# A change to a kernel

A Trainium2 kernel in Tile. Each change is traced through the code before it is run; then its result is given, and at the end why.

## The inputs

From the reference program:

~~~python
D_MODEL = 1024
BATCH = 1
SEQ = 256
DEPTH = 2
HEAD_DIM = 64
Q_BLOCK = 128
ROPE_THETA = 10000.0
EPS = 1e-6
NSA_HEADS = 8
NSA_KV_GROUPS = 2
NSA_CMP_LEN = 32
NSA_CMP_STRIDE = 16
NSA_CMP_HIDDEN = 128
NSA_SEL_LEN = 64
NSA_SEL_TOPK = 16
NSA_WINDOW = 512
FORCE_SCORE = 1e9
NSA_WIDTH = NSA_HEADS * HEAD_DIM
NSA_KV_WIDTH = NSA_KV_GROUPS * HEAD_DIM
FOX_HEADS = 8
FOX_WIDTH = FOX_HEADS * HEAD_DIM
MEM_LEN = 256
MEM_HEADS = 4
MEM_HEAD_DIM = 128
MEM_WIDTH = MEM_HEADS * MEM_HEAD_DIM
N_BRANCH = 3
IN_SPLITS = (NSA_WIDTH, 6 * NSA_KV_WIDTH, 3 * NSA_HEADS, NSA_WIDTH,
             3 * FOX_WIDTH, FOX_HEADS, FOX_WIDTH,
             MEM_WIDTH, MEM_WIDTH,
             N_BRANCH * D_MODEL)
IN_WIDTH = sum(IN_SPLITS)
kernel_name = 'hybrid_nsa_fox_memory_block'
_drawn_inputs = setup_inputs
def setup_inputs(seed: int = 0) -> dict:
    key = jax.random.key(seed)
    ks = jax.random.split(key, 24)
    f32 = jnp.float32
    L = DEPTH
    def nrm(k, shape, scale):
        return jax.random.normal(k, shape, f32) * scale
    def gain(k, shape):
        return 1.0 + 0.05 * jax.random.normal(k, shape, f32)
    cmp_in = NSA_CMP_LEN * HEAD_DIM
    return {
        'x': nrm(ks[0], (BATCH, SEQ, D_MODEL), 1.0),
        'mem': nrm(ks[1], (BATCH, MEM_LEN, D_MODEL), 1.0),
        'norm_g': gain(ks[2], (L, D_MODEL)),
        'mem_norm_g': gain(ks[3], (L, D_MODEL)),
        'w_in': nrm(ks[4], (L, D_MODEL, IN_WIDTH), D_MODEL ** -0.5),
        'nsa_q_norm': gain(ks[5], (L, HEAD_DIM)),
        'nsa_k_norm': gain(ks[6], (L, 3, HEAD_DIM)),
        'cmp_pe_k': nrm(ks[7], (L, NSA_CMP_LEN, HEAD_DIM), 0.1),
        'cmp_w1_k': nrm(ks[8], (L, cmp_in, NSA_CMP_HIDDEN), cmp_in ** -0.5),
        'cmp_w2_k': nrm(ks[9], (L, NSA_CMP_HIDDEN, HEAD_DIM), NSA_CMP_HIDDEN ** -0.5),
        'cmp_pe_v': nrm(ks[10], (L, NSA_CMP_LEN, HEAD_DIM), 0.1),
        'cmp_w1_v': nrm(ks[11], (L, cmp_in, NSA_CMP_HIDDEN), cmp_in ** -0.5),
        'cmp_w2_v': nrm(ks[12], (L, NSA_CMP_HIDDEN, HEAD_DIM), NSA_CMP_HIDDEN ** -0.5),
        'fox_q_norm': gain(ks[13], (L, HEAD_DIM)),
        'fox_k_norm': gain(ks[14], (L, HEAD_DIM)),
        'fox_f_bias': jax.random.uniform(ks[15], (L, FOX_HEADS), f32, 1.0, 4.0),
        'mem_q_norm': gain(ks[16], (L, MEM_HEAD_DIM)),
        'mem_k_norm': gain(ks[17], (L, MEM_HEAD_DIM)),
        'w_mem_kv': nrm(ks[18], (L, D_MODEL, 2 * MEM_WIDTH), D_MODEL ** -0.5),
        'w_branch_a': nrm(ks[19], (L, NSA_WIDTH, D_MODEL), NSA_WIDTH ** -0.5),
        'w_branch_b': nrm(ks[20], (L, FOX_WIDTH, D_MODEL), FOX_WIDTH ** -0.5),
        'w_branch_m': nrm(ks[21], (L, MEM_WIDTH, D_MODEL), MEM_WIDTH ** -0.5),
        'w_out': nrm(ks[22], (L, D_MODEL, D_MODEL), D_MODEL ** -0.5),
    }
def setup_inputs(seed=0):
    import zlib
    import numpy as np
    out = dict(_drawn_inputs(seed))
    spreads = {}
    factors = {'norm_g': 3.022,
     'mem_norm_g': 8.0,
     'nsa_q_norm': 8.0,
     'nsa_k_norm': 8.0,
     'cmp_pe_k': 8.0,
     'cmp_pe_v': 4.378,
     'fox_q_norm': 8.0,
     'fox_k_norm': 8.0,
     'mem_q_norm': 8.0,
     'mem_k_norm': 8.0}
    for name, (base, spread) in spreads.items():
        noise = np.random.default_rng([zlib.crc32(name.encode()), seed]).standard_normal(out[name].shape)
        drawn = base * np.exp(spread * noise) if base else spread * noise
        out[name] = __import__('jax').numpy.asarray(drawn.astype(out[name].dtype))
    for name, factor in factors.items():
        out[name] = (out[name] * factor).astype(out[name].dtype)
    return out
~~~

## The kernel

This version passes the check below. Parts that the changes do not touch are left out, as marked.

~~~python
from contextlib import ExitStack
import numpy as np
import concourse.bass as bass
import concourse.tile as tile
from concourse import mybir
from concourse._compat import with_exitstack
F32 = mybir.dt.float32
F32R = mybir.dt.float32r
BF16 = mybir.dt.bfloat16
AF = mybir.ActivationFunctionType
ALU = mybir.AluOpType
AXX = mybir.AxisListType.X
D = 1024
T = 256
NT = 2
NEG = -1e30
EPS = 1e-6
C_Q, C_K1, C_K2, C_SA = 0, 512, 1024, 1304
C_FQ, C_FK, C_FV, C_F, C_SB = 1816, 2328, 2840, 3352, 3360
C_MQ, C_SM, C_MG = 3872, 4384, 4896
def shape_constants():
# ... lines 22 to 27 left out
    ident = np.eye(128, dtype=np.float32)
    p = np.arange(128)
    ntri = -(p[:, None] <= p[None, :]).astype(np.float32)
    even = (p[:, None] == 2 * np.arange(64)[None, :]).astype(np.float32)
    odd = (p[:, None] == 2 * np.arange(64)[None, :] + 1).astype(np.float32)
# ... lines 33 to 41 stand in the diff
    cm = np.where(p[None, :] <= p[:, None], 0.0, NEG).astype(np.float32)
    cstb = np.concatenate([ident, cm], 1).astype(ml_dtypes.bfloat16)
# ... lines 44 to 49 stand in the diff
    sb = ctx.enter_context(tc.tile_pool(name="sb", bufs=1))
    ps = ctx.enter_context(tc.tile_pool(name="ps", bufs=1, space=bass.MemoryType.PSUM))
    def S(shape, tag, bufs=1, dt=F32):
        return sb.tile(shape, dt, tag=tag, name=tag, bufs=bufs)
    def bank(tag, bufs):
# ... lines 55 to 61 stand in the diff
    def stream():
        def mkv(l):
            return split_rows(I["w_mem_kv"][l], 0, 512) + split_rows(I["w_mem_kv"][l], 512, 512)
        out = mkv(0)
        for l in range(2):
# ... lines 67 to 83 stand in the diff
                out += mkv(1)
# ... lines 85 to 96 stand in the diff
            v, n = raw.rearrange("p (k f) -> p k f", k=2), sum(c.shape[1] for c in spec)
        c0 = 0
        for c in spec:
            nc.sync.dma_start(v[:, :, c0:c0 + c.shape[1]], c.rearrange("(k p) f -> p k f", p=128))
            c0 += c.shape[1]
        loaded.append((v, n))
    def split_w():
        if len(parts) == len(W):
            return
        v, n = loaded[len(parts)]
# ... lines 107 to 112 stand in the diff
    used = [0]
    def next_w():
        q = used[0]
        used[0] += 1
        while len(parts) < min(q + 1 + LEAD, len(W)):
            while len(loaded) < min(len(parts) + RAW, len(W)) and len(loaded) <= len(parts):
                load_w()
            split_w()
        return parts[q]
    clock = [0]
    conts, units, pipe = [], [], [None, None]
    def later(d, fn):
        conts.append((clock[0] + d, fn))
    def tick():
        clock[0] += 1
        t_, p_ = pipe
        pipe[1], pipe[0] = t_, None
        if t_:
            t_.transpose()
        if p_:
            p_.product()
        if units:
            u_ = units.pop(0)
            u_.scores()
            pipe[0] = u_
        due = [c for c in conts if c[0] <= clock[0]]
        conts[:] = [c for c in conts if c[0] > clock[0]]
        for _, fn in due:
            fn()
    done_ = set()
    def mark(k):
        done_.add(k)
    def need(k):
        for _ in range(60):
# ... lines 147 to 150 left out
    def gemm_steps(act, pp, g, last, consume):
        hi, lo = act[:2]
        wh, wl, n = next_w()
        for t in range(NT):
            ts = slice(t * 128, (t + 1) * 128)
            o_ = pp[t][:, :n]
            for k in range(2):
                kg = g * 2 + k
# ... lines 159 to 164 left out
    def gemm(act, kk, consume, between=None):
        pp = [pmm(), pmm()]
        for g in range(kk // 2):
            gemm_steps(act, pp, g, g == kk // 2 - 1, consume)
            if between:
                between(g)
    cst = S([128, cst_d.shape[1]], "cst")
# ... lines 172 to 181 stand in the diff
    load_w()
    load_w()
    off = [0]
    def take(n):
        off[0] += n
        return cst[:, off[0] - n:off[0]]
    ident = take(128)
    cos = take(128).rearrange("p (t d) -> p t d", t=2)
    sin = take(128).rearrange("p (t d) -> p t d", t=2)
    ntri = take(128)
    sel = [take(64), take(64)]
    cmask = take(30).rearrange("p (t n) -> p t n", t=2)
# ... lines 194 to 201 stand in the diff
        evq[0] += 1
        if evq[0] % 2:
            nc.scalar.activation(dst, src, AF.Copy)
        else:
            nc.vector.tensor_copy(dst, src)
    def b3(ap, nh, w):
        return ap[:, :, None].to_broadcast([ap.shape[0], nh, w])
    def heads(p, n):
        return p.rearrange("p (h d) -> p h d", h=n)
    def rstd_of(ss, width, tag, scale=1.0):
# ... lines 212 to 218 left out
    def ss_heads(src, nh, w, scale=1.0):
        sq = T2()[:, :nh * w]
        ss = S([128, 8], "ss", bufs=6)[:, :nh]
        nc.scalar.activation(sq, src, AF.Square, scale=scale)
        nc.vector.tensor_reduce(ss, heads(sq, nh), axis=AXX, op=ALU.add)
# ... lines 224 to 235 stand in the diff
        for k in range(4):
            nc.tensor.transpose(q[:, k * 128:(k + 1) * 128], src[:, k * 128:(k + 1) * 128], ident)
        ts = slice(t * 128, (t + 1) * 128)
        split_evac(hi[:, k0:k0 + 4, ts], lo[:, k0:k0 + 4, ts], q.rearrange("p (k t) -> p k t", k=4), scale)
    def rope(dst, src, nh, Ct, St):
        tmp = heads(T2()[:, :nh * 64], nh)
        nc.vector.tensor_tensor(dst, src, Ct, op=ALU.mult)
        nc.vector.tensor_tensor(tmp[:, :, 0:32], src[:, :, 32:64], St[:, :, 0:32], op=ALU.mult)
        nc.vector.tensor_tensor(tmp[:, :, 32:64], src[:, :, 0:32], St[:, :, 32:64], op=ALU.mult)
        nc.gpsimd.tensor_tensor(dst, dst, tmp, op=ALU.add)
# ... lines 246 to 253 stand in the diff
        mT = act_pair(8, "aT")
        rm = []
        for t in range(NT):
# ... lines 257 to 263 stand in the diff
                    later(1 + 2 * t + k0 // 4, f)
                else:
                    f()
# ... lines 267 to 277 left out
        if spread:
            later(5, stats)
        else:
# ... lines 281 to 289 stand in the diff
            def s1():
                kn = T2()[:, :512]
                nc.vector.tensor_tensor(heads(kn, 4), heads(p, 4), b3(r, 4, 128), op=ALU.mult)
                def s2():
# ... lines 294 to 304 stand in the diff
    class Out:
        def __init__(self, per_o, dv, done):
            self.per_o, self.dv, self.done, self.left = per_o, dv, done, per_o
            self.O = None
# ... lines 309 to 312 left out
    class Unit:
        def __init__(self, nk, qs, ks, vs, out, o0, causal):
            self.nk, self.qs, self.ks, self.vs, self.out, self.o0, self.causal = nk, qs, ks, vs, out, o0, causal
            self.nh = 512 // nk
        def scores(self):
            nh, nk = self.nh, self.nk
            sp = pS().rearrange("p (h k) -> p h k", h=nh)
# ... lines 320 to 328 left out
            for h in range(nh):
                nc.scalar.activation(self.P[:, h * nk:(h + 1) * nk], sp[:, h, :], AF.Exp, bias=m[:, h:h + 1])
        def transpose(self):
# ... lines 332 to 338 stand in the diff
            for h in range(self.nh):
                for kb in range(nkb):
                    b = h * nkb + kb
                    nc.tensor.matmul(O[:, self.o0 + h, :], self.PT[:, b * 128:(b + 1) * 128], self.vs[h](kb),
                                     start=(kb == 0), stop=(kb == nkb - 1))
            self.out.left -= self.nh
            if self.out.left == 0:
                self.out.done(O)
    def attn_units(t, qT, kT, V, nheads, dv, causal, done):
        nk = T if (t == 1 or not causal) else 128
        nh = 512 // nk
        per_o = 4 if dv == 64 else 2
        res = []
        for o0 in range(0, nheads, per_o):
            out = Out(per_o, dv, lambda O, o0=o0: done(o0, per_o, O))
            for h0 in range(o0, o0 + per_o, nh):
                hs = range(h0, h0 + nh)
# ... lines 356 to 361 stand in the diff
    for t in range(NT):
        nc.sync.dma_start(x[t], I["x"][0, t * 128:(t + 1) * 128, :])
    nc.sync.dma_start(cst[:, 128:], cst_d[:, 128:])
    nc.sync.dma_start(cstb, cstb_d)
    for l in range(2):
        sm = S([128, 264], "smallp")
        g4 = sm[:, 0:256].rearrange("p (a d) -> p a d", a=4)
        nc.sync.dma_start(sm[:, 0:64], bcast(I["nsa_q_norm"], 128, l * 64, 64))
# ... lines 370 to 377 stand in the diff
        nc.sync.dma_start(gcol[0:64, 0:1], col("fox_q_norm"))
        nc.sync.dma_start(gcol[0:64, 1:2], col("fox_k_norm"))
        nc.sync.dma_start(gcol[:, 2:3], col("mem_q_norm"))
# ... lines 381 to 383 left out
        for i, nm in enumerate(("k", "v")):
# ... lines 385 to 387 left out
        mg = S([128, 1], "mg")
# ... lines 389 to 403 left out
        hT = act_pair(8, "aT")
        def norm_x():
            for t in range(NT):
                xn = S([128, D], "t4", bufs=2)
                ss = S([128, 1], "ssx", bufs=4)
# ... lines 409 to 416 stand in the diff
        later(1, norm_x)
        need("mem")
# ... lines 419 to 432 stand in the diff
            def s1():
                nc.vector.tensor_tensor(kr, kr, b3(r, 2, 64), op=ALU.mult)
# ... lines 435 to 455 stand in the diff
                for t in range(NT):
                    for a in range(2):
# ... lines 458 to 460 left out
            for g in range(2):
                src = q[:, g * 128:(g + 1) * 128].rearrange("p (n c) -> p c n", c=8)
# ... lines 463 to 474 left out
        def forget():
# ... lines 476 to 494 left out
            def s2():
                cp = pT()
                nc.tensor.matmul(cp[:, 0:8], ntri, lf[:, 0, :], start=True, stop=True)
                nc.tensor.matmul(cp[:, 8:16], ntri, lf[:, 1, :], start=True, stop=False)
                nc.tensor.matmul(cp[:, 8:16], nones, lf[:, 0, :], start=False, stop=True)
# ... lines 500 to 506 stand in the diff
            rope(qr, heads(p, 8), 8, tb(Ct[:, t, 0, :], 8), tb(St[:, t, 0, :], 8))
            def s1():
                qp = T2()[:, :512].rearrange("p (j g d) -> p j g d", j=4, g=2)
                for g in range(2):
                    nc.vector.tensor_tensor(qp[:, :, g, :], qr[:, g * 4:g * 4 + 4, :], b3(r[:, g * 4:g * 4 + 4], 4, 64),
                                            op=ALU.mult)
                def s2():
# ... lines 514 to 527 stand in the diff
            def s1():
                q = pT()
                nc.tensor.transpose(q[:, 0:60], ch, ident[0:60, 0:60])
                hs = S([128, 30], "cmphs", bufs=2)
                nc.vector.tensor_reduce(hs, q[:, 0:60].rearrange("p (a n) -> p n a", a=2), axis=AXX, op=ALU.add)
                th = S([128, 30], "cmpth", bufs=2)
# ... lines 534 to 546 left out
            def key(sT):
                kp = pT()
                nc.tensor.matmul(kp[0:30, 0:64], sT, w2[:, 0, :], start=True, stop=True)
                kk = S([30, 64], "ckk")
# ... lines 551 to 555 left out
                def s4():
                    kn = S([30, 2, 64], "ckn")
                    for g in range(2):
                        nc.vector.scalar_tensor_tensor(kn[:, g, :], kk, r, g4[0:30, 1, :], op0=ALU.mult, op1=ALU.mult)
# ... lines 560 to 583 stand in the diff
                cc = half * 8 + c
                nc.tensor.matmul(hp[0:60, 0:128], Lhl[i][:, cc, 0:60], wh[:, c, :], start=(cc == 0), stop=False,
                                 skip_group_check=True)
                nc.tensor.matmul(hp[0:30, 0:128], Lhl[i][:, cc, 0:30], wl[:, c, :], start=False, stop=(cc == 15),
# ... lines 588 to 603 stand in the diff
                nc.vector.tensor_reduce(m, sm_, axis=AXX, op=ALU.max)
                nc.vector.tensor_scalar(m, m, -1e29, None, op0=ALU.max)
                nc.vector.tensor_tensor(sm_, sm_, b3(m, 8, 15), op=ALU.subtract)
                self.e = S([128, 8, 16], "ce")
                nc.gpsimd.memset(self.e, 0.0)
                nc.scalar.activation(self.e[:, :, 0:15], sm_, AF.Exp)
# ... lines 610 to 616 stand in the diff
                    nc.vector.tensor_tensor(e, e, b3(d, 8, 16), op=ALU.mult)
                norm()
            def transpose(self):
                q = pT()
                nc.tensor.transpose(q[:, 0:128], self.e.rearrange("p h n -> p (h n)"), ident)
# ... lines 622 to 644 stand in the diff
        def on_fqk(dst, is_q):
            def f(t, p):
# ... lines 647 to 665 left out
                    later(2 + t, lambda: s2(4))
                later(1, s1)
# ... lines 668 to 689 stand in the diff
                need(("o" + key, l, t))
                nc.gpsimd.tensor_tensor(os_[t], os_[t], sg[:, t, :], op=ALU.mult)
                def g():
                    to_T(res, os_[t], t, 0)
                    mark(("oT" + key, l, t))
                later(1, g)
            for t in range(NT):
                f(t)
            return res
        def simple(qT, kT_, V_, nheads, dv, causal, key):
            os_ = [S([128, 512], "o", bufs=2) for t in range(NT)]
            for t in range(NT):
                def done(h0, nh, O, t=t):
                    rd = S([128, 4], "rd", bufs=4)[:, :nh]
                    nc.vector.reciprocal(rd, O[:, :, dv])
                    nc.vector.tensor_tensor(heads(os_[t], nheads)[:, h0:h0 + nh, :], O[:, :, 0:dv], b3(rd, nh, dv),
                                            op=ALU.mult)
                    if h0 + nh == nheads:
                        mark(("o" + key, l, t))
                units.extend(attn_units(t, qT, kT_, V_, nheads, dv, causal, done))
            return os_
        def merge_gate():
            th = [S([128, NT, 512], "t4", bufs=2) for n in range(2)]
# ... lines 713 to 717 left out
        def branch(i, act, th, key):
            need(("oT" + key, l, 0))
            need(("oT" + key, l, 1))
            for n in range(2):
                def f(t, p, n=n):
                    uv, tn = u[:, t, n * 512:(n + 1) * 512], th[n][:, t]
                    if i == 0:
                        nc.vector.scalar_tensor_tensor(uv, tn, 1.0, p, op0=ALU.add, op1=ALU.mult)
                    else:
                        nc.vector.scalar_tensor_tensor(tn, tn, 1.0, p, op0=ALU.add, op1=ALU.mult)
                        nc.gpsimd.tensor_tensor(uv, uv, tn, op=ALU.add)
# ... lines 729 to 739 stand in the diff
                z = T2()[:, :512]
                nc.vector.tensor_tensor(heads(z, 4), heads(p, 4), b3(r, 4, 128), op=ALU.mult)
                def s2():
# ... lines 743 to 761 stand in the diff
        uT = act_pair(8, "aT")
        branch(2, om_, th, "m")
        pp = [[pmm() for t in range(NT)] for n in range(2)]
        def on_out(n):
            def f(t, p):
                ns = slice(n * 512, (n + 1) * 512)
                nc.vector.tensor_tensor(x[t][:, ns], p, x[t][:, ns], op=ALU.add)
                if l == 1:
                    nc.sync.dma_start(out_d[0, t * 128:(t + 1) * 128, ns], x[t][:, ns])
            return f
        for n, g in ((0, 0), (0, 1), (1, 0), (1, 1), (0, 2), (0, 3), (1, 2), (1, 3)):
            gemm_steps(uT, pp[n], g, g == 3, on_out(n))
            if l == 0 and (n, g) == (1, 1):
                mrow, gbm = mem_load()
# ... lines 776 to 800 left out
~~~

## The check

Each version is built for the chip and then run in the instruction-level simulator with its race detector on. The run must end, and the outputs must be finite and agree with the reference within bounds. A version can fail by a data race, a semaphore race, a deadlock, NaN or inf, wrong values, a read of memory that it has not written, or a refusal by the build. The simulator fills memory that was never written with NaN and refuses most reads of bytes that still belong to an earlier tile. Tile gives a tile its slot at its first write; tiles of one tag take their slots in the order in which the code first writes them, while other ready work may be reordered; a deadlock over slots is found when the kernel is built. The race detector takes semaphore waits and drains, with what follows from them, as order. Queue order serves between TensorE's matmuls and transposes, except in the row-tile case below; on another engine it does not order a compute instruction's write after an earlier compute instruction's read, whatever the distance. It also counts as data races, when nothing orders them, two engines on one PSUM bank and 32-partition quadrant, reads included; two matmuls from different row tiles of one tiling mode into one bank and quadrant; and two Pool instructions in which different Q7 cores both read or both write the same 16 partitions, the cores being counted from each operand's start partition. A wait on an engine's compute instruction covers its earlier compute instructions. Most reads of SBUF or PSUM bytes last written under another tensor's name are refused, padding included.

## Change 1, to the kernel above

~~~diff
--- before.py
+++ after.py
@@ -33,9 +33,7 @@
     t = np.arange(T).reshape(NT, 128).T
     n = np.arange(15)
     cmask = np.where(16 * n[None, None, :] + 31 <= t[:, :, None], 0.0, NEG).astype(np.float32)
-    rows = np.arange(128)
-    r, g = rows // 32, (rows // 16) % 2
-    bmask = 0.5 * ((g * 4 + r)[:, None] == np.arange(8)[None, :]).astype(np.float32)
+    bmask = 0.5 * (p[:, None] // 16 == np.arange(8)[None, :]).astype(np.float32)
     parts = [ident, cos2, sin2, ntri, even, odd, cmask, bmask]
     cst = np.concatenate([a.reshape(128, -1) for a in parts], 1).astype(np.float32)
     import ml_dtypes
@@ -44,6 +42,7 @@
     return np.ascontiguousarray(cst), np.ascontiguousarray(cstb)
 def bcast(ap, parts, offset, n):
     return bass.AP(tensor=ap.tensor, offset=ap.offset + offset, ap=[[0, parts], [1, n]])
+ZB = True
 @with_exitstack
 def hybrid_kernel(ctx: ExitStack, tc, I, cst_d, cstb_d, out_d):
     nc = tc.nc
@@ -55,7 +54,7 @@
         return lambda: ps.tile([128, 512], F32, tag=tag, name=tag, bufs=bufs)
     pmm, pS, pT, pO = bank("mm", 4), bank("S", 1), bank("T", 2), bank("O", 1)
     def T2():
-        return S([128, 520], "t2", bufs=6)
+        return S([128, 520], "t2", bufs=5)
     def split_rows(w, c0, n):
         k = w.shape[0]
         return [[w[r:r + 256, c0:c0 + n]] for r in range(0, k, 256)]
@@ -67,17 +66,21 @@
             w = I["w_in"][l]
             out += split_rows(w, C_K1, 512)
             out += [a + b for a, b in zip(split_rows(w, C_K2, 280), split_rows(w, C_F, 8))]
-            out += split_rows(w, C_Q, 512)
+            out += split_rows(w, C_Q, 512) + [a + ["grd"] for a in split_rows(w, C_SA, 512)]
             cw = [[I[f"cmp_w1_{nm}"][l][r:r + 1024, :]] for nm in ("k", "v") for r in (0, 1024)]
             for a, b in zip(split_rows(w, C_FK, 512), cw):
                 out += [a, b]
-            for c in ( C_FQ, C_FV, C_SA, C_MQ, C_SB, C_SM, C_MG, C_MG + 512):
+            for c in (C_FQ, C_FV, C_MQ, C_SB, C_SM, C_MG, C_MG + 512):
                 out += split_rows(w, c, 512)
             for i, nm in enumerate("abm"):
                 if i:
                     out += split_rows(w, C_MG + i * D, 512) + split_rows(w, C_MG + i * D + 512, 512)
                 for n in (0, 512):
-                    out += split_rows(I[f"w_branch_{nm}"][l], n, 512)
+                    wb = I[f"w_branch_{nm}"][l]
+                    if i == 0:
+                        out += [[wb[g * 256 + r:g * 256 + r + 128, n:n + 512] for g in range(2)] for r in (0, 128)]
+                    else:
+                        out += split_rows(wb, n, 512)
             o0, o1 = split_rows(I["w_out"][l], 0, 512), split_rows(I["w_out"][l], 512, 512)
             out += o0[:2] + o1[:2] + o0[2:] + o1[2:]
             if l == 0:
@@ -85,12 +88,18 @@
         return out
     W = stream()
     loaded, parts = [], []
-    RAW, LEAD, WB = 4, 1, 2
+    RAW, LEAD, WB = 3, 1, 2
     def load_w():
         if len(loaded) == len(W):
             return
-        spec = W[len(loaded)]
+        spec = [c for c in W[len(loaded)] if c != "grd"]
         raw = S([128, 1024], "wraw", bufs=RAW)
+        if spec[0].shape[0] == 128:
+            v, n = raw.rearrange("p (k f) -> p k f", k=2), 512
+            for g, c in enumerate(spec):
+                nc.sync.dma_start(v[g * 64:(g + 1) * 64], c.rearrange("(k d) f -> d k f", d=64))
+            loaded.append((v, n))
+            return
         if spec[0].shape[0] == 1024:
             v, n = raw.rearrange("p (k f) -> p k f", k=8), 128
         else:
@@ -107,6 +116,14 @@
         k = v.shape[1]
         wh = S([128, 1024], "whi", bufs=WB, dt=F32R).rearrange("p (k f) -> p k f", k=k)
         wl = S([128, 1024], "wlo", bufs=WB, dt=F32R).rearrange("p (k f) -> p k f", k=k)
+        if "grd" in W[len(parts)]:
+            for j in range(2):
+                src = v[:, j].rearrange("p (g r d) -> p g r d", g=2, r=4)
+                h_, l_ = [w_[:, j].rearrange("p (r g d) -> p g r d", g=2, r=4) for w_ in (wh, wl)]
+                nc.scalar.activation(h_, src, AF.Copy)
+                nc.vector.tensor_tensor(l_, src, h_.bitcast(F32), op=ALU.subtract)
+            parts.append((wh, wl, n))
+            return
         nc.scalar.activation(wh[:, :, :n], v[:, :, :n], AF.Copy)
         nc.vector.tensor_tensor(wl[:, :, :n], v[:, :, :n], wh[:, :, :n].bitcast(F32), op=ALU.subtract)
         parts.append((wh, wl, n))
@@ -172,10 +189,15 @@
     cstb = S([128, 256], "cstb", dt=BF16)
     identb, cmb = cstb[:, 0:128], cstb[:, 128:256]
     mrow0 = S([128, NT, D], "big")
-    gb0 = S([128, D], "gb")
-    for c in (0, 512):
+    def gain_rows(ap, offset):
+        h = [S([128, 512], tag, bufs=2) for tag in ("PTh", "PTl")]
+        for i in range(2):
+            nc.sync.dma_start(h[i], bcast(ap, 128, offset + i * 512, 512))
+        return h
+    gb0 = [S([128, 512], tag, bufs=2) for tag in ("PTh", "PTl")]
+    for i, c in enumerate((0, 512)):
         nc.sync.dma_start(mrow0[:, 0, c:c + 512], I["mem"][0, 0:128, c:c + 512])
-        nc.sync.dma_start(gb0[:, c:c + 512], bcast(I["mem_norm_g"], 128, c, 512))
+        nc.sync.dma_start(gb0[i], bcast(I["mem_norm_g"], 128, c, 512))
         if c == 0:
             nc.scalar.dma_start(cst[:, 0:128], cst_d[:, 0:128])
     nc.sync.dma_start(mrow0[:, 1], I["mem"][0, 128:256, :])
@@ -194,8 +216,7 @@
     bmask = take(8)
     mhalf = S([128, 16], "mhalf")
     nc.gpsimd.memset(mhalf, -0.5)
-    nones = S([128, 128], "nones")
-    nc.gpsimd.memset(nones, -1.0)
+    nones = ntri[:, 127:128].to_broadcast([128, 128])
     x = [S([128, D], f"x{t}") for t in range(NT)]
     evq = [0]
     def evac(dst, src):
@@ -224,12 +245,12 @@
         return ss
     def split_evac(hi, lo, src, scale=1.0):
         nc.scalar.activation(hi, src, AF.Copy, scale=scale)
-        if scale == 1.0:
+        if isinstance(scale, float) and scale == 1.0:
             nc.vector.tensor_tensor(lo, src, hi.bitcast(F32), op=ALU.subtract)
         else:
             nc.vector.scalar_tensor_tensor(lo, src, scale, hi.bitcast(F32), op0=ALU.mult, op1=ALU.subtract)
     def act_pair(kk, tag):
-        return (S([128, kk, T], tag + "h", bufs=2, dt=F32R), S([128, kk, T], tag + "l", bufs=2, dt=F32R))
+        return [S([128, kk * T], tag + hl, bufs=2, dt=F32R).rearrange("p (k t) -> p k t", k=kk) for hl in "hl"]
     def to_T(dst, src, t, k0, scale=1.0):
         hi, lo = dst[:2]
         q = pT()
@@ -246,8 +267,8 @@
     def tb(ap, nh):
         return ap[:, None, :].to_broadcast([128, nh, 64])
     def mem_load():
-        mrow, gb = S([128, NT, D], "big"), S([128, D], "gb")
-        nc.sync.dma_start(gb, bcast(I["mem_norm_g"], 128, D, D))
+        mrow = S([128, NT, D], "big")
+        gb = gain_rows(I["mem_norm_g"], D)
         nc.sync.dma_start(mrow, I["mem"][0].rearrange("(t p) d -> p t d", p=128))
         return mrow, gb
     def mem_norm(mrow, gb, spread):
@@ -257,7 +278,7 @@
             xn = S([128, D], "t4", bufs=2)
             for k0 in (0, 4):
                 ks = slice(k0 * 128, k0 * 128 + 512)
-                nc.vector.tensor_tensor(xn[:, ks], mrow[:, t, ks], gb[:, ks], op=ALU.mult)
+                nc.vector.tensor_tensor(xn[:, ks], mrow[:, t, ks], gb[k0 // 4], op=ALU.mult)
                 def f(xn=xn, t=t, k0=k0):
                     to_T(mT, xn[:, k0 * 128:k0 * 128 + 512], t, k0)
                 if spread:
@@ -281,9 +302,8 @@
             stats()
         return mT, rm
     def mem_kv(l, mT, rm):
-        KT = S([128, 4, T], "mKT")
-        V = S([128, NT, 4, 129], "mV")
-        nc.gpsimd.memset(V[:, :, :, 128:129], 2.0)
+        KT = [S([128, 4, T], f"mK{i}", dt=F32R) for i in range(2)]
+        V = [S([128, NT, 512], f"mV{i}", dt=F32R) for i in range(2)]
         def on_k(t, p):
             ss = ss_heads(p, 4, 128, scale=rm[t])
             r = rstd_of(ss, 128, "rmk", rm[t])
@@ -294,11 +314,13 @@
                     q = pT()
                     for h in range(4):
                         nc.tensor.transpose(q[:, h * 128:(h + 1) * 128], kn[:, h * 128:(h + 1) * 128], ident)
-                    evac(KT[:, :, t * 128:(t + 1) * 128], q.rearrange("p (h t) -> p h t", h=4))
+                    ts = slice(t * 128, (t + 1) * 128)
+                    split_evac(KT[0][:, :, ts], KT[1][:, :, ts], q.rearrange("p (h t) -> p h t", h=4))
                 later(1 + t, s2)
             later(1, s1)
         def on_v(t, p):
-            nc.scalar.activation(V[:, t, :, 0:128], heads(p, 4), AF.Copy, scale=rm[t])
+            nc.scalar.activation(V[0][:, t], p, AF.Copy, scale=rm[t])
+            nc.vector.scalar_tensor_tensor(V[1][:, t], p, rm[t], V[0][:, t].bitcast(F32), op0=ALU.mult, op1=ALU.subtract)
         gemm(mT, 8, on_k)
         gemm(mT, 8, on_v)
         return KT, V
@@ -332,7 +354,7 @@
             q = pT()
             for b in range(4):
                 nc.tensor.transpose(q[:, b * 128:(b + 1) * 128], self.P[:, b * 128:(b + 1) * 128], ident)
-            self.PT = S([128, 512], "PT", bufs=2)
+            self.PT = S([128, 512], "PTh", bufs=2)
             evac(self.PT, q)
         def product(self):
             O, nkb = self.out.tile(), self.nk // 128
@@ -356,6 +378,62 @@
                 res.append(Unit(nk, [lambda h=h: qT(h, t) for h in hs], [lambda h=h: kT(h, nk) for h in hs],
                                 [lambda kb, h=h: V(h, kb) for h in hs], out, h0 - o0, causal))
         return res
+    class OutT:
+        def __init__(self, n, done):
+            self.left, self.done, self.O = n, done, None
+        def add(self, cols, lhsT, rhs):
+            first = self.O is None
+            if first:
+                self.O = pO()
+            nc.tensor.matmul(self.O[:, cols], lhsT, rhs, start=first, stop=False, skip_group_check=True)
+        def close(self):
+            self.left -= 1
+            if self.left == 0:
+                self.done(self.O)
+    class UnitT:
+        def __init__(self, groups, score, gate, value, out, cols):
+            self.groups, self.score, self.gate, self.value, self.out, self.cols = groups, score, gate, value, out, cols
+        def scores(self):
+            n = self.groups
+            w = 512 // n
+            bank_ = pS()
+            self.score(bank_)
+            sp = bank_.rearrange("p (h k) -> p h k", h=n)
+            m = S([128, 4], "m", bufs=4)[:, :n]
+            nc.vector.tensor_reduce(m, sp, axis=AXX, op=ALU.max, negate=True)
+            self.P = S([128, 512], "P", bufs=2)
+            d = S([128, 4], "d", bufs=4)[:, :n]
+            for h in range(n):
+                nc.scalar.activation(self.P[:, h * w:(h + 1) * w], sp[:, h, :], AF.Exp, bias=m[:, h:h + 1],
+                                     accum_out=d[:, h:h + 1])
+            nc.vector.reciprocal(d, d)
+            if self.gate is not None:
+                g = self.gate()
+                dg = d if len(g.shape) == 2 else heads(d, g.shape[1])
+                nc.vector.tensor_tensor(dg, dg, g, op=ALU.mult)
+            P3 = heads(self.P, n)
+            nc.gpsimd.tensor_tensor(P3, P3, b3(d, n, w), op=ALU.mult)
+        def transpose(self):
+            q = pT()
+            for b in range(2):
+                for j in range(2):
+                    o_ = (b * 2 + j) * 128
+                    i_ = (j * 2 + b) * 128
+                    nc.tensor.transpose(q[:, o_:o_ + 128], self.P[:, i_:i_ + 128], ident)
+            self.PT = [S([128, 512], tag, bufs=2, dt=F32R) for tag in ("PTh", "PTl")]
+            split_evac(self.PT[0], self.PT[1], q)
+        def product(self):
+            for b in range(2):
+                vh, vl = self.value(b)
+                ph, pl = [x_[:, b * 256:(b + 1) * 256] for x_ in self.PT]
+                self.out.add(self.cols, vh, ph)
+                self.out.add(self.cols, vh, pl)
+                self.out.add(self.cols, vl, ph)
+            self.out.close()
+    Vp = [S([128, 2, NT, 192], f"Vp{i}", dt=F32R) for i in range(2)]
+    kcT = [S([128, 2, 16], f"kcT{i}", dt=F32R) for i in range(2)]
+    for z_ in Vp + kcT:
+        nc.gpsimd.memset(z_.bitcast(F32) if ZB else z_, 0.0)
     mT, rm = mem_norm(mrow0, gb0, False)
     load_w()
     load_w()
@@ -370,8 +448,7 @@
         nc.sync.dma_start(sm[:, 64:256], bcast(I["nsa_k_norm"], 128, l * 192, 192))
         fbias = sm[:, 256:264]
         nc.sync.dma_start(fbias, bcast(I["fox_f_bias"], 128, l * 8, 8))
-        gb = S([128, D], "gb")
-        nc.sync.dma_start(gb, bcast(I["norm_g"], 128, l * D, D))
+        gb = gain_rows(I["norm_g"], l * D)
         gcol = S([128, 4], "gcol")
         nc.gpsimd.memset(gcol, 1.0)
         col = lambda name: I[name][l:l + 1, :].rearrange("a p -> p a")
@@ -409,8 +486,10 @@
                 nc.scalar.activation(xn, x[t], AF.Square, accum_out=ss)
                 r = rstd_of(ss, D, "rx")
                 def f(t=t, xn=xn, r=r):
-                    nc.vector.scalar_tensor_tensor(xn, x[t], r, gb, op0=ALU.mult, op1=ALU.mult)
                     for k0 in (0, 4):
+                        ks = slice(k0 * 128, k0 * 128 + 512)
+                        nc.vector.scalar_tensor_tensor(xn[:, ks], x[t][:, ks], r, gb[k0 // 4],
+                                                       op0=ALU.mult, op1=ALU.mult)
                         later(1 + k0 // 4 + t, lambda k0=k0: to_T(hT, xn[:, k0 * 128:k0 * 128 + 512], t, k0))
                 later(1 + t, f)
             later(5, lambda: mark(("h", l)))
@@ -419,14 +498,12 @@
         mKT, mV = mem_kv(l, mT, rm)
         done_.discard("mem")
         need(("h", l))
-        ksT, kwT = S([128, T], "ksT"), S([128, T], "kwT")
-        Vs, Vw = S([128, NT, 2, 65], "Vs"), S([128, NT, 2, 65], "Vw")
-        nc.gpsimd.memset(Vs[:, :, :, 64:65], 4.0)
-        nc.gpsimd.memset(Vw[:, :, :, 64:65], 4.0)
+        KH = S([128, 2, 2, T], "KH", dt=F32R)
+        KL = S([128, 2, T], "KL", dt=F32R)
         kcr = S([128, NT, 2, 2, 64], "kcr")
         gat = S([128, NT, 8, 3], "gat")
         fz = S([128, NT, 8], "fz")
-        def rope_k(t, p, i, kT_):
+        def rope_k(t, p, i):
             r = rstd_of(ss_heads(p, 2, 64), 64, "rk")
             kr = heads(T2()[:, :128], 2)
             rope(kr, heads(p, 2), 2, tb(Ct[:, t, i, :], 2), tb(St[:, t, i, :], 2))
@@ -435,21 +512,32 @@
                 def s2():
                     q = pT()
                     nc.tensor.transpose(q[:, 0:128], kr.rearrange("p h d -> p (h d)"), ident)
-                    evac(kT_[:, t * 128:(t + 1) * 128], q[:, 0:128])
+                    ts = slice(t * 128, (t + 1) * 128)
+                    for g in range(2):
+                        gs, os_ = slice(g * 64, (g + 1) * 64), slice(64 - g * 64, 128 - g * 64)
+                        nc.scalar.activation(KH[gs, g, i - 1, ts], q[gs, 0:128], AF.Copy)
+                        nc.vector.tensor_copy(KH[os_, g, i - 1, ts], q[gs, 0:128])
+                        nc.vector.tensor_tensor(KL[gs, i - 1, ts], q[gs, 0:128], KH[gs, g, i - 1, ts].bitcast(F32),
+                                                op=ALU.subtract)
                 later(1 + t, s2)
             later(1, s1)
+        def put_v(t, p, br):
+            hi, lo = [heads(v[:, br, t, :], 3)[:, 0:3:2, :] for v in Vp]
+            nc.scalar.activation(hi, heads(p, 2), AF.Copy)
+            nc.vector.tensor_tensor(lo, heads(p, 2), hi.bitcast(F32), op=ALU.subtract)
         def on_k1(t, p):
             nc.scalar.activation(kcr[:, t, 1], heads(p[:, 128:256], 2), AF.Copy)
-            nc.scalar.activation(Vs[:, t, :, 0:64], heads(p[:, 384:512], 2), AF.Copy)
-            rope_k(t, p[:, 256:384], 1, ksT)
+            put_v(t, p[:, 384:512], 0)
+            rope_k(t, p[:, 256:384], 1)
             rope(kcr[:, t, 0], heads(p[:, 0:128], 2), 2, tb(cos[:, t, :], 2), tb(sin[:, t, :], 2))
         def on_k2(t, p):
-            nc.scalar.activation(Vw[:, t, :, 0:64], heads(p[:, 128:256], 2), AF.Copy)
+            put_v(t, p[:, 128:256], 1)
             nc.scalar.activation(gat[:, t], p[:, 256:280].rearrange("p (h c) -> p h c", c=3), AF.Tanh, scale=0.5)
             nc.vector.tensor_tensor(fz[:, t], p[:, 280:288], fbias, op=ALU.add)
-            rope_k(t, p[:, 0:128], 2, kwT)
+            rope_k(t, p[:, 0:128], 2)
         gemm(hT, 8, on_k1)
-        Lhl = [S([128, 16, 60], f"Lhl{i}", dt=F32R) for i in range(2)]
+        Lhl = [S([128, 1024], tag, bufs=2, dt=F32R)[:, :960].rearrange("p (c n) -> p c n", c=16)
+               for tag in ("oTh", "oTl")]
         def compress_in(i):
             q = pT()
             for g in range(2):
@@ -500,7 +588,7 @@
                 nc.vector.tensor_copy(ncs.rearrange("p t h -> p (t h)"), cp[:, 0:16])
             later(2, s2)
         later(1, forget)
-        nqT = S([128, 4, T], "nqT")
+        QA = S([128, 2, 4, T], "big", dt=F32R)
         def on_q(t, p):
             r = rstd_of(ss_heads(p, 8, 64), 64, "rq", scale=0.125)
             qr = heads(T2()[:, :512], 8)
@@ -514,14 +602,47 @@
                     q = pT()
                     for j in range(4):
                         nc.tensor.transpose(q[:, j * 128:(j + 1) * 128], qp[:, j].rearrange("p g d -> p (g d)"), ident)
-                    evac(nqT[:, :, t * 128:(t + 1) * 128], q.rearrange("p (j t) -> p j t", j=4))
-                    mark(("q", l, t))
+                    q = q.rearrange("p (j t) -> p j t", j=4)
+                    ts = slice(t * 128, (t + 1) * 128)
+                    for g in range(2):
+                        gs, os_ = slice(g * 64, (g + 1) * 64), slice(64 - g * 64, 128 - g * 64)
+                        nc.scalar.activation(QA[gs, g, :, ts], q[gs], AF.Copy)
+                        nc.vector.tensor_tensor(QA[os_, g, :, ts], q[gs], QA[gs, g, :, ts].bitcast(F32),
+                                                op=ALU.subtract)
                 later(1 + t, s2)
             later(1, s1)
         gemm(hT, 8, on_q)
-        kcT = S([128, 32], "kcT")
-        Vc = S([128, 8, 64], "Vc")
-        nc.gpsimd.memset(kcT, 0.0)
+        def on_silu(dst):
+            def f(_, p):
+                th = T2()[:, :512]
+                nc.scalar.activation(th, p, AF.Tanh, scale=0.5)
+                nc.vector.scalar_tensor_tensor(dst(_), th, 1.0, p, op0=ALU.add, op1=ALU.mult)
+            return f
+        def silu_path():
+            sg = S([128, NT, 512], "sg", bufs=2)
+            gemm(hT, 8, on_silu(lambda t: sg[:, t, :]))
+            return sg
+        def silu_path_T():
+            sg = S([128, 4, T], "sg", bufs=2)
+            hi, lo = hT
+            pp = [pmm(), pmm()]
+            for q in range(4):
+                wh, wl, _ = next_w()
+                for j in range(4):
+                    o_ = pp[j // 2][:, (j % 2) * 256:(j % 2 + 1) * 256]
+                    for k in range(2):
+                        kg = q * 2 + k
+                        ch, cl = [w_[:, k, j * 128:(j + 1) * 128] for w_ in (wh, wl)]
+                        nc.tensor.matmul(o_, ch, hi[:, kg, :], start=(kg == 0 and j % 2 == 0), stop=False,
+                                         skip_group_check=True)
+                        nc.tensor.matmul(o_, ch, lo[:, kg, :], start=False, stop=False, skip_group_check=True)
+                        nc.tensor.matmul(o_, cl, hi[:, kg, :], start=False, stop=(kg == 7), skip_group_check=True)
+                    if q == 3 and j % 2:
+                        on_silu(lambda i: sg[:, 2 * i:2 * i + 2, :].rearrange("p j t -> p (j t)"))(j // 2, pp[j // 2])
+                tick()
+            return sg
+        sgA = silu_path_T()
+        Vc = S([128, 512], "o", bufs=2).rearrange("p (r g d) -> p r g d", r=4, g=2)
         def compress_out(i, hp):
             ch = S([60, 128], "cmph", bufs=2)
             nc.scalar.activation(ch, hp[0:60, 0:128], AF.Copy)
@@ -560,24 +681,24 @@
                     def s5():
                         q2 = pT()
                         nc.tensor.transpose(q2[:, 0:30], kn.rearrange("p g d -> p (g d)"), ident[0:30, 0:30])
+                        nc.scalar.activation(kcT[0][:, :, 0:15], heads(q2[:, 0:30], 2), AF.Copy)
                         for g in range(2):
-                            nc.vector.tensor_copy(kcT[g * 64:(g + 1) * 64, g * 16:g * 16 + 15],
-                                                  q2[g * 64:(g + 1) * 64, g * 15:g * 15 + 15])
-                        mark(("kc", l))
+                            gs = slice(g * 64, (g + 1) * 64)
+                            nc.vector.tensor_tensor(kcT[1][gs, g, 0:15], q2[gs, g * 15:g * 15 + 15],
+                                                    kcT[0][gs, g, 0:15].bitcast(F32), op=ALU.subtract)
                     later(1, s5)
                 later(1, s4)
             def value(sT):
                 vp = pT()
                 nc.tensor.matmul(vp[:, 0:64], sT.rearrange("p r g n -> p (r g n)"), w2[:, 1, :], start=True, stop=True)
-                nc.vector.tensor_tensor(Vc, vp[:, 0:64][:, None, :].to_broadcast([128, 8, 64]), b3(bmask, 8, 64),
+                nc.vector.tensor_tensor(Vc.rearrange("p r g d -> p (r g) d"), vp[:, 0:64][:, None, :].to_broadcast([128, 8, 64]), b3(bmask, 8, 64),
                                         op=ALU.mult)
-                mark(("vc", l))
             later(1, s1)
         cbox = []
         def compress_step(j):
             i, half = divmod(j, 2)
             if half == 0:
-                cbox[:] = [pO()]
+                cbox[:] = [pmm()]
             hp = cbox[0]
             wh, wl, _ = next_w()
             for c in range(8):
@@ -588,16 +709,17 @@
                                  skip_group_check=True)
             if half:
                 compress_out(i, hp)
-        oa = [S([128, 512], "o", bufs=2) for t in range(NT)]
         class Cmp:
-            def __init__(self, t):
-                self.t = t
+            def __init__(self, t, out):
+                self.t, self.out = t, out
             def scores(self):
                 t = self.t
                 sp = pS()[:, 0:128].rearrange("p (h n) -> p h n", n=16)
-                for r in range(4):
-                    nc.tensor.matmul(sp[:, 2 * r:2 * r + 2, :].rearrange("p h n -> p (h n)"),
-                                     nqT[:, r, t * 128:(t + 1) * 128], kcT, start=True, stop=True)
+                ts = slice(t * 128, (t + 1) * 128)
+                for g in range(2):
+                    for r in range(4):
+                        nc.tensor.matmul(sp[:, 2 * r + g, :], QA[:, g, r, ts], kcT[0][:, g, :], start=True, stop=False)
+                        nc.tensor.matmul(sp[:, 2 * r + g, :], QA[:, g, r, ts], kcT[1][:, g, :], start=False, stop=True)
                 sm_ = S([128, 8, 15], "csm")
                 nc.vector.tensor_tensor(sm_, sp[:, :, 0:15], cmask[:, t, None, :].to_broadcast([128, 8, 15]), op=ALU.add)
                 m = S([128, 8], "cm")
@@ -610,7 +732,7 @@
                 def norm():
                     e, d = self.e, S([128, 8], "cd")
                     nc.vector.tensor_reduce(d, e, axis=AXX, op=ALU.add)
-                    nc.vector.tensor_scalar(d, d, 0.5, 4.0, op0=ALU.max, op1=ALU.mult)
+                    nc.vector.tensor_scalar(d, d, 0.5, None, op0=ALU.max)
                     nc.vector.reciprocal(d, d)
                     nc.vector.tensor_tensor(heads(d, 4), heads(d, 4), gat[:, t, :, 0].rearrange("p (g r) -> p r g", g=2),
                                             op=ALU.mult)
@@ -622,23 +744,50 @@
                 self.eT = S([128, 128], "eT")
                 evac(self.eT, q[:, 0:128])
             def product(self):
-                oc = pO()
-                nc.tensor.matmul(oc, self.eT, Vc.rearrange("p h d -> p (h d)"), start=True, stop=True)
-                nc.vector.tensor_tensor(oa[self.t], oa[self.t], oc, op=ALU.add)
-                mark(("oa", l, self.t))
-        def nsa_done(t, bi):
-            def done(h0, nh, O):
-                rd = S([128, 4], "rd", bufs=4)
-                nc.vector.reciprocal(rd, O[:, :, 64])
-                nc.vector.tensor_tensor(rd, rd, gat[:, t, h0:h0 + 4, bi + 1], op=ALU.mult)
-                ov = heads(oa[t], 8)[:, h0:h0 + 4, :]
-                if bi == 0:
-                    nc.vector.tensor_tensor(ov, O[:, :, 0:64], b3(rd, 4, 64), op=ALU.mult)
-                else:
-                    tm = heads(T2()[:, :256], 4)
-                    nc.vector.tensor_tensor(tm, O[:, :, 0:64], b3(rd, 4, 64), op=ALU.mult)
-                    nc.gpsimd.tensor_tensor(ov, ov, tm, op=ALU.add)
-            return done
+                for r in range(4):
+                    self.out.add(slice(r * 128, (r + 1) * 128), Vc[:, r].rearrange("p g d -> p (g d)"), self.eT)
+                self.out.close()
+        oa_ = act_pair(4, "oT")
+        def nsa_units(t):
+            ts = slice(t * 128, (t + 1) * 128)
+            def done(O):
+                pr = T2()[:, :512]
+                p3 = heads(pr, 4)
+                nc.vector.scalar_tensor_tensor(p3, heads(O, 4), 0.25, sgA[:, :, ts], op0=ALU.mult, op1=ALU.mult)
+                split_evac(oa_[0][:, :, ts], oa_[1][:, :, ts], p3)
+                mark(("oTa", l, t))
+            out = OutT(5 if t == 0 else 9, done)
+            res = []
+            for br in ((None,) if t == 0 else (0, 1)):
+                for g in range(2):
+                    for r0 in (0, 2):
+                        gs = slice(g * 64, (g + 1) * 64)
+                        def score(bank_, br=br, g=g, r0=r0, gs=gs):
+                            if br is None:
+                                md, n = heads(bank_, 4), 4
+                                kh, kl = KH[:, g, :, 0:128], KL[gs, :, 0:128]
+                            else:
+                                md, n = heads(bank_, 2)[:, :, 128:256], 2
+                                kh, kl = KH[:, g, br, :], KL[gs, br, :]
+                            nc.tensor.matmul(md, identb, cmb[:, None, :].to_broadcast([128, n, 128]),
+                                             start=True, stop=False, skip_group_check=True)
+                            for j in range(2):
+                                o_ = bank_[:, j * 256:(j + 1) * 256]
+                                nc.tensor.matmul(o_, QA[:, g, r0 + j, ts], kh, start=False, stop=False,
+                                                 skip_group_check=True)
+                                nc.tensor.matmul(o_, QA[gs, g, r0 + j, ts], kl, start=False, stop=(j == 1),
+                                                 skip_group_check=True)
+                        h0 = g * 4 + r0
+                        if br is None:
+                            gate = lambda h0=h0: gat[:, t, h0:h0 + 2, 1:3]
+                            value = lambda b, g=g: [v[:, b, 0, g * 64:g * 64 + 128] for v in Vp]
+                        else:
+                            gate = lambda h0=h0, br=br: gat[:, t, h0:h0 + 2, 1 + br]
+                            value = lambda b, g=g, br=br: [v[:, br, b, g * 64:g * 64 + 128] for v in Vp]
+                        res.append(UnitT(4 if br is None else 2, score, gate, value, out,
+                                         slice(r0 * 128, (r0 + 2) * 128)))
+            res.append(Cmp(t, out))
+            return res
         fqT, fkT = S([65, 8, T], "fqT"), S([65, 8, T], "fkT")
         fV = S([128, NT, 8, 65], "fV")
         nc.gpsimd.memset(fV[:, :, :, 64:65], 2.0)
@@ -668,22 +817,9 @@
             return f
         gemm(hT, 8, on_fqk(fkT, False), between=compress_step)
         for t in range(NT):
-            for bi, (kT_, V_) in enumerate(((ksT, Vs), (kwT, Vw))):
-                units.extend(attn_units(
-                    t, lambda h, t: nqT[(h // 4) * 64:(h // 4 + 1) * 64, h % 4, t * 128:(t + 1) * 128],
-                    lambda h, nk, kT_=kT_: kT_[(h // 4) * 64:(h // 4 + 1) * 64, 0:nk],
-                    lambda h, kb, V_=V_: V_[:, kb, h // 4, :], 8, 64, True, nsa_done(t, bi)))
-        units.extend([Cmp(0), Cmp(1)])
+            units.extend(nsa_units(t))
         gemm(hT, 8, on_fqk(fqT, True))
         gemm(hT, 8, lambda t, p: nc.scalar.activation(fV[:, t, :, 0:64], heads(p, 8), AF.Copy))
-        def silu_path():
-            sg = S([128, NT, 512], "sg", bufs=2)
-            def f(t, p):
-                th = T2()[:, :512]
-                nc.scalar.activation(th, p, AF.Tanh, scale=0.5)
-                nc.vector.scalar_tensor_tensor(sg[:, t, :], th, 1.0, p, op0=ALU.add, op1=ALU.mult)
-            gemm(hT, 8, f)
-            return sg
         def finish(os_, sg, key):
             res = act_pair(4, "oT")
             def f(t):
@@ -729,11 +865,9 @@
                     if i == 2:
                         later(2 if n == 0 else 1, lambda: to_T(uT, uv, t, n * 4, 0.5))
                 gemm(act, 4, f)
-        sg = silu_path()
-        oa_ = finish(oa, sg, "a")
         ob = simple(lambda h, t: fqT[:, h, t * 128:(t + 1) * 128], lambda h, nk: fkT[:, h, 0:nk],
                     lambda h, kb: fV[:, kb, h, :], 8, 64, True, "b")
-        mqT = S([128, 4, T], "mqT")
+        mq = [S([128, 4, T], f"mq{i}", dt=F32R) for i in range(2)]
         def on_mq(t, p):
             r = rstd_of(ss_heads(p, 4, 128), 128, "rmk")
             def s1():
@@ -743,19 +877,40 @@
                     q = pT()
                     for h in range(4):
                         nc.tensor.transpose(q[:, h * 128:(h + 1) * 128], z[:, h * 128:(h + 1) * 128], ident)
-                    nc.scalar.activation(mqT[:, :, t * 128:(t + 1) * 128], q.rearrange("p (h t) -> p h t", h=4),
-                                         AF.Copy, scale=mg)
+                    ts = slice(t * 128, (t + 1) * 128)
+                    split_evac(mq[0][:, :, ts], mq[1][:, :, ts], q.rearrange("p (h t) -> p h t", h=4), mg)
                 later(1 + t, s2)
             later(1, s1)
         gemm(hT, 8, on_mq)
         sg = silu_path()
         ob_ = finish(ob, sg, "b")
-        om = simple(lambda h, t: mqT[:, h, t * 128:(t + 1) * 128], lambda h, nk: mKT[:, h, 0:nk],
-                    lambda h, kb: mV[:, kb, h, :], 4, 128, False, "m")
-        sg = silu_path()
+        sgM = silu_path_T()
+        om_ = act_pair(4, "oT")
+        def mem_units():
+            res = []
+            for h0 in (0, 2):
+                def done(O, h0=h0):
+                    pr = T2()[:, :512]
+                    nc.vector.scalar_tensor_tensor(heads(pr, 2), heads(O, 2), 0.5, sgM[:, h0:h0 + 2, :],
+                                                   op0=ALU.mult, op1=ALU.mult)
+                    split_evac(om_[0][:, h0:h0 + 2, :], om_[1][:, h0:h0 + 2, :], heads(pr, 2))
+                    mark(("oTm", l, h0 // 2))
+                out = OutT(2, done)
+                for j in range(2):
+                    h = h0 + j
+                    def score(bank_, h=h):
+                        for t in range(NT):
+                            ts = slice(t * 128, (t + 1) * 128)
+                            o_ = bank_[:, t * 256:(t + 1) * 256]
+                            for i_, (a, b) in enumerate(((0, 0), (1, 0), (0, 1))):
+                                nc.tensor.matmul(o_, mq[a][:, h, ts], mKT[b][:, h, :], start=(t == 0 and i_ == 0),
+                                                 stop=(i_ == 2), skip_group_check=True)
+                    value = lambda b, h=h: [v[:, b, h * 128:(h + 1) * 128] for v in mV]
+                    res.append(UnitT(2, score, None, value, out, slice(j * 256, (j + 1) * 256)))
+            return res
+        units.extend(mem_units())
         th = merge_gate()
         branch(0, oa_, th, "a")
-        om_ = finish(om, sg, "m")
         th = merge_gate()
         branch(1, ob_, th, "b")
         th = merge_gate()
~~~

### Trace

1. The diff, hunk by hunk.
 - `bmask` is re-indexed to p//16. `ZB` is added. `T2` goes from 6 to 5 slots and `RAW` from 4 to 3.
 - The stream moves `C_SA` behind `C_Q` with a "grd" mark, and branch a gets 128-row pieces. `load_w` and `split_w` get matching cases.
 - Gains move to tags PTh/PTl, and `nones` becomes a broadcast of `ntri`.
 - `split_evac` accepts an AP scale, and `act_pair` becomes flat. Memory K, V and q become F32R pairs.
 - `OutT`, `UnitT`, `Vp`, `KH`, `KL` and `QA` (tag "big") are new, and `kcT` becomes an F32R pair. `Lhl` uses oTh/oTl, and `Vc` uses "o".
 - `compress_step` takes `pmm`. `Cmp` accumulates into `OutT`. `silu_path_T` and `mem_units` are new, and some marks are removed.

2. Stream order against use. The order is K1, K2, Q, SA, FK interleaved with cmp, FQ, FV, MQ, SB, SM, MG pair, branch a. The code calls `on_q`, `silu_path_T`, FK with `compress_step`, FQ, FV, `on_mq`, `silu_path`, `silu_path_T`, `merge_gate`, `branch(0...)`. These agree; the K2 call stands in left-out lines.

3. Weight permutations. For "grd", original column (g r d) goes to (r g d), so chunk r of `silu_path_T` has partitions (g,d).
 - Branch a: piece r=0 loads rows g*256+0..127 to `v[g*64:(g+1)*64]` as (d,k). Partition is (g,d) and k is head r. Piece r=128 gives r=2,3. With kg=2g+k this matches `oa_[:, r, t]`.

4. `silu_path_T` PSUM flags. At q=0, j=0, k=0, `start` is true and clears the bank's bits. At j=1, k=0 there is no start; its columns 256..511 have clear bits and overwrite, as the Trainium skill's PSUM page states for groups on disjoint columns. j=2 opens the second bank. At q=3, j=1 the bank is complete and is read once. Closed.

5. Split keys and queries. `KH[gs,g]` holds K hi, and `KH[os_,g]` the same rounded value copied across. `QA[gs,g]` holds q hi and `QA[os_,g]` holds q lo. The 128-row product gives qhi·khi + qlo·khi, and `QA[gs]`×`KL[gs]` adds qhi·klo. Each subtract has one PSUM input and one SBUF input, so there is no second PSUM input and no cross-quadrant SBUF pair.
 - Do row tiles collide? Within a unit, the 64-row matmuls all use one g, hence one row tile. The next unit with the other g writes the S bank (one slot) only after the exponentials have read it. Closed.

6. Mask for t=1: `md` covers columns 128:256 and 384:512 with start, clearing the bank. The score matmuls overwrite keys 0..127 and add on keys 128..255. For t=0, all four blocks get the causal mask and `kh` supplies (branch, key) as 2×128 into 256 columns. Element counts agree; whether the builder wants equal rank is not shown.

7. `UnitT` transpose and product. P blocks are (j,b) and PT blocks are (b,j).
 - For t=0, b is the branch: `v[:, b, 0, ...]`. For t=1, b is the key tile. Columns (j,query) go to r0*128..+256.
 - `Vp` has thirds [V0,0,V1]; slice 0:128 gives [V0,0] and 64:192 gives [0,V1], so output partition is g*64+d. The zero third is written by the memset before the loop, and `put_v` touches thirds 0 and 2 only.
 - Counts: 4+1=5 and 8+1=9 closes, matching `OutT(5...)` and `OutT(9...)`.

8. Compression. `q2` rows are (g' d) with kn duplicated, so `kcT[0][:, g, 0:15]` has K_g in both halves; `kcT[1]` has lo in gs and memset zeros elsewhere. `sT` flattens (r g n), so the row's block is p//16 = 2r+g, equal to the new `bmask` and to `Vc`'s (r g). eT partition is (2r+g)*16+n. The match is complete.

9. Scale factors. The old ones column of 4 becomes 0.25 in `done`, and the old 2.0 for memory becomes 0.5. The 4.0 in `Cmp` norm is dropped for the same reason. `nones` is column 127 of `ntri`, where p<=127 always, so it is -1. Consistent.

10. Emission order with the marks removed. `Cmp(0)` is fifth in `units`, which fill after the FK gemm. If each gemm step ticks once, FQ takes four ticks, so its scores come at FV's first tick and its product two later. The key chain starts after FK step 2, the value chain after FK step 4. Some chain lines are left out. The printed delays are one tick each, leaving ticks to spare.

11. Slots. Is there a cycle over oTh/oTl, with two slots? First-write order is `Lhl`, `oa_`, `ob_`, `om_`. `om_`'s first write waits for `oa_`'s last read in `branch(0...)`, which the code emits later. That branch needs weights, mm banks, `th` and `u`, none of which depends on `om_`. The two waiting `pr` tiles hold two of five t2 slots, and O is freed by the read into `pr`. Other ready work may go ahead, so no cycle follows.
 - "big": mrow0, QA, u, mrow, QA, u, each dead before the next. "o": `Vc` plus two outputs over two slots; `Vc` dies at `Cmp(1)`, before Fox t=1.
 - "sg": `sgM` needs `sgA` dead, after 14 units. PTh: gains are read before units of their layer.
 - mm: `hp` takes a bank freed by `silu_path_T`.

12. Space. Added is roughly mK 4, mV 4, mq 4, KH 4, KL 2, Vp 6, PTl 4 KiB. Removed is roughly Lhl 7.5, gb 4, nqT 4, raw 4, ksT/kwT 2, Vs/Vw 2, Vc 2, t2 2 KiB. Net is near zero.

13. Builder matters. `Vp` and `kcT` are F32R and zeroed through `bitcast(F32)`; a demand that every F32R matmul operand come from a rounding write would refuse it. No printed line shows such a rule, and zero is exact either way. The 64-row F32R matmuls and the stride-0 `nones` weight are likewise legal by what is stated.

14. Weighing. No step reached a fault. The riskiest new access is the read of `Vp`'s zero third, closed by `nc.gpsimd.memset(z_.bitcast(F32) if ZB else z_, 0.0)`. The remaining doubt is a builder refusal, or the reuse of oTh by `om_`. A pass is forecast.

Verdict before the run: it passes the check (chance of passing: 71 in 100).

### Result

The version passed the check.

## Why change 1 passed

A near version failed with a data race:

~~~text
PsumBankConflict: PSUM bank conflict (core 0): PE WRITE(S_1525) and the earlier PE WRITE(S_1525) both use PSUM bank 6, partitions 0-31, and nothing orders them: the earlier instruction is PE instruction #664 and engine PE is only synchronized with PE instructions through #636. PSUM collision: two Tensor Engine matmuls from different row tiles (stationary operands at SBUF partitions 0 and 64, tiling mode 64x128) write the same PSUM bank quadrant (partitions 0-127 and 0-127) without ordering. The PE array runs different row tiles of one tiling mode concurrently; on trn2 this is NRT error 1004 (PSUM_COLLISION) at 4 or more fp32 columns per matmul and silently wrong sums at 1-2 columns.
[cut]
~~~

From that version to this one (the hunks that bear on the fault; 4 others are left out):

~~~diff
--- before.py
+++ after.py
@@ -684,5 +682,9 @@
                         q2 = pT()
                         nc.tensor.transpose(q2[:, 0:30], kn.rearrange("p g d -> p (g d)"), ident[0:30, 0:30])
-                        split_evac(kcT[0][:, :, 0:15], kcT[1][:, :, 0:15], heads(q2[:, 0:30], 2))
+                        nc.scalar.activation(kcT[0][:, :, 0:15], heads(q2[:, 0:30], 2), AF.Copy)
+                        for g in range(2):
+                            gs = slice(g * 64, (g + 1) * 64)
+                            nc.vector.tensor_tensor(kcT[1][gs, g, 0:15], q2[gs, g * 15:g * 15 + 15],
+                                                    kcT[0][gs, g, 0:15].bitcast(F32), op=ALU.subtract)
                     later(1, s5)
                 later(1, s4)
@@ -716,8 +718,7 @@
                 ts = slice(t * 128, (t + 1) * 128)
                 for g in range(2):
-                    gs = slice(g * 64, (g + 1) * 64)
                     for r in range(4):
                         nc.tensor.matmul(sp[:, 2 * r + g, :], QA[:, g, r, ts], kcT[0][:, g, :], start=True, stop=False)
-                        nc.tensor.matmul(sp[:, 2 * r + g, :], QA[gs, g, r, ts], kcT[1][gs, g, :], start=False, stop=True)
+                        nc.tensor.matmul(sp[:, 2 * r + g, :], QA[:, g, r, ts], kcT[1][:, g, :], start=False, stop=True)
                 sm_ = S([128, 8, 15], "csm")
                 nc.vector.tensor_tensor(sm_, sp[:, :, 0:15], cmask[:, t, None, :].to_broadcast([128, 8, 15]), op=ALU.add)
@@ -745,6 +746,5 @@
             def product(self):
                 for r in range(4):
-                    rs = slice(r * 32, (r + 1) * 32)
-                    self.out.add(slice(r * 128, (r + 1) * 128), Vc[rs].rearrange("p g d -> p (g d)"), self.eT[rs])
+                    self.out.add(slice(r * 128, (r + 1) * 128), Vc[:, r].rearrange("p g d -> p (g d)"), self.eT)
                 self.out.close()
         oa_ = act_pair(4, "oT")
~~~

The change was most exposed where `Cmp.scores` puts both groups into one `S` tile with no evacuation between them. The printed version keeps every stationary operand at full depth: `QA[:, g, r, ts]` against `kcT[0][:, g, :]`, then `kcT[1][:, g, :]`. All 16 matmuls span 128 partitions from partition 0, so no second row tile arises. The spare half of `kcT[1]` is zero: the memset wrote it, and `s5` writes only `kcT[1][gs, g, 0:15]`.

The near version used `QA[gs, g, r, ts], kcT[1][gs, g, :]`. For g=0 the stationary operand starts at partition 0, for g=1 at 64. The message names exactly these, "tiling mode 64x128", both writes to S_1525; likely a g=0 low-part matmul and a g=1 one. The full-depth matmul between them did not order them. The deciding rule is in the message and the check, and the Trainium skill's PSUM page supports it: different row tiles of one mode may not write one bank and quadrant unordered.

The near `product`, with `Vc[rs]` and `self.eT[rs]`, put four 32-row tiles into one O bank; likely the same fault, though no printed message shows it. Now it reads all 128 rows. In `UnitT` one unit uses one g, and the next waits for the single `S` slot.

On a chip. No chip run of this version is shown, and a pass in the simulator leaves that open.

The trace in hindsight. The reasons were incomplete: step 5 raised the row-tile question and closed it for `UnitT` only, by one g per unit plus the single S slot. `Cmp.scores`, which covers both g in one tile, was never put to it, though step 8 supplied the needed fact, "memset zeros elsewhere". Step 14 named `Vp`'s zero third as riskiest, while the near run failed on row tiles.

No step that bears on the verdict is false. Step 4 has a slip: it says the bank "is read once", but `on_silu`'s `f` reads `p` in the tanh and again in the multiply; the second read waits for `th`, so nothing follows from it. Recounted: 4+1=5 and 8+1=9 closes, 14 units, added about 28 KiB against 27.5.

Step 2 (the K2 call) and step 10 (chain lines, ticks per gemm step) rested on left-out lines. The run settles for the checker step 6's ranks, step 11's slots and step 13's builder doubts.

To carry over. When a change splits a contraction over partition halves, list the start partition of each stationary operand among all matmuls that write one PSUM tile before it is read, in every class that does so; two row tiles of one mode that write one bank and quadrant there need an order between them, and full-depth operands, here with a zeroed half of `kcT[1]`, avoid the second row tile.
